# A change to a kernel

A Trainium2 kernel in raw Bass. Each change is traced through the code before it is run; then its result is given, and at the end why.

## The inputs

From the reference program:

~~~python
D_MODEL = 1024
BATCH = 1
SEQ = 1024
DEPTH = 2
DEC_BATCH = 1
DEC_SEQ = 32
PAST_LEN = 512
CHUNK = 64
Q_BLOCK = 128
N_PAIRS = DEPTH // 2
HEAD_DIM = 64
H_A = 4
DH_A = 64
A_W = H_A * 2 * DH_A
H_B = 8
B_LEFT = 8
REL_CLIP = 128
B_W = H_B * HEAD_DIM
H_C = 8
KV_C = 2
C_WINDOW = 128
C_LEFT = C_WINDOW // CHUNK
C_W = H_C * HEAD_DIM
C_KV = KV_C * HEAD_DIM
H_D = 8
D_W = H_D * HEAD_DIM
H_IDX = 4
D_IDX = 64
TOPK_MAX = 256
NUM_BUCKETS = 32
MAX_DISTANCE = 128
H_T5 = H_A + H_C + H_D
D_FF = -(-(8 * D_MODEL) // (3 * 256)) * 256
N_IN_EVEN = 3 * A_W + 3 * B_W
N_IN_ODD = C_W + 2 * C_KV + D_W + 2 * HEAD_DIM + H_IDX * D_IDX + D_IDX + H_IDX
D_MIX_EVEN = A_W + B_W
D_MIX_ODD = C_W + D_W
ALPHA = (2 * DEPTH) ** 0.25
BETA = (8 * DEPTH) ** -0.25
LN_EPS = 1e-5
NEG = -1e30
kernel_name = 'hybrid_chunk_streaming_encoder_step'
_drawn_inputs = setup_inputs
def setup_inputs(seed: int = 0) -> dict:
    key = jax.random.key(seed)
    ks = jax.random.split(key, 20)
    f32 = jnp.float32
    def nrm(k, shape, scale):
        return jax.random.normal(k, shape, f32) * scale
    b_win = min(B_LEFT * CHUNK, PAST_LEN)
    c_win = min(C_WINDOW, PAST_LEN)
    return {
        'x_prompt': nrm(ks[0], (BATCH, SEQ, D_MODEL), 1.0),
        'x_sample': nrm(ks[1], (DEC_BATCH, DEC_SEQ, D_MODEL), 1.0),
        'cache_a_kv': nrm(ks[2], (N_PAIRS, DEC_BATCH, PAST_LEN, 2, H_A, 2 * DH_A), 1.0),
        'cache_b_kv': nrm(ks[3], (N_PAIRS, DEC_BATCH, b_win, 2, H_B, HEAD_DIM), 1.0),
        'cache_c_kv': nrm(ks[4], (N_PAIRS, DEC_BATCH, c_win, 2, KV_C, HEAD_DIM), 1.0),
        'cache_d_kv': nrm(ks[5], (N_PAIRS, DEC_BATCH, PAST_LEN, 2, HEAD_DIM), 1.0),
        'cache_d_kidx': nrm(ks[6], (N_PAIRS, DEC_BATCH, PAST_LEN, D_IDX), 1.0),
        't5_table': nrm(ks[7], (NUM_BUCKETS, H_T5), 0.3),
        'w_in_even': nrm(ks[8], (N_PAIRS, D_MODEL, N_IN_EVEN), D_MODEL ** -0.5),
        'w_out_even': nrm(ks[9], (N_PAIRS, D_MIX_EVEN, D_MODEL), BETA * D_MIX_EVEN ** -0.5),
        'lambda_a': nrm(ks[10], (N_PAIRS, 4, DH_A), 0.1),
        'subln_a': 1.0 + nrm(ks[11], (N_PAIRS, 2 * DH_A), 0.02),
        'relb_b': nrm(ks[12], (N_PAIRS, 2 * REL_CLIP + 1, H_B), 0.3),
        'w_in_odd': nrm(ks[13], (N_PAIRS, D_MODEL, N_IN_ODD), D_MODEL ** -0.5),
        'w_out_odd': nrm(ks[14], (N_PAIRS, D_MIX_ODD, D_MODEL), BETA * D_MIX_ODD ** -0.5),
        'sinks_c': nrm(ks[15], (N_PAIRS, H_C), 0.5),
        'ln_g': 1.0 + nrm(ks[16], (DEPTH, 2, D_MODEL), 0.02),
        'ln_b': nrm(ks[17], (DEPTH, 2, D_MODEL), 0.02),
        'w_ffn_in': nrm(ks[18], (DEPTH, D_MODEL, 2 * D_FF), D_MODEL ** -0.5),
        'w_ffn_out': nrm(ks[19], (DEPTH, D_FF, D_MODEL), BETA * D_FF ** -0.5),
    }
def setup_inputs(seed=0):
    import zlib
    import numpy as np
    out = dict(_drawn_inputs(seed))
    spreads = {}
    factors = {'cache_b_kv': 3.058, 'subln_a': 23.114, 'relb_b': 8.0, 'sinks_c': 55.235}
    for name, (base, spread) in spreads.items():
        noise = np.random.default_rng([zlib.crc32(name.encode()), seed]).standard_normal(out[name].shape)
        drawn = base * np.exp(spread * noise) if base else spread * noise
        out[name] = __import__('jax').numpy.asarray(drawn.astype(out[name].dtype))
    for name, factor in factors.items():
        out[name] = (out[name] * factor).astype(out[name].dtype)
    return out
~~~

## The kernel

This version passes the check below. Parts that the changes do not touch are left out, as marked.

~~~python
import math
from contextlib import ExitStack
import numpy as np
import concourse.bass as bass
from concourse import mybir
F32 = mybir.dt.float32
F32R = mybir.dt.float32r
BF16 = mybir.dt.bfloat16
I32 = mybir.dt.int32
ALU = mybir.AluOpType
ACT = mybir.ActivationFunctionType
P = 128
D_MODEL, SEQ, DEC, PAST, DEPTH = 1024, 1024, 32, 512, 2
# ... lines 14 to 16 left out
NT = SEQ // P
D_FF = -(-(8 * D_MODEL) // (3 * 256)) * 256
GROUPS = D_FF // (2 * P)
HD = 64
ALPHA = (2 * DEPTH) ** 0.25
LN_EPS = 1e-5
NEG = -1e30
# ... lines 24 to 27 left out
H_A, H_B, H_C, H_D = 4, 8, 8, 8
# ... lines 29 to 32 left out
MAPS = 2
CACHE = {"A": PAST // P, "B": PAST // P, "C": 1, "D": PAST // P}
WINDOW = {"A": NT, "B": 5, "C": 2, "D": NT}
def tile_spec(kind, t):
    if t == NT:
        nk = CACHE[kind] * P + DEC
        return DEC, SEQ, SEQ, nk, (WINDOW[kind] - CACHE[kind] - 1) * P, NT
    j0 = max(0, t + 1 - WINDOW[kind])
    nk = (t + 1 - j0) * P
    return P, t * P, j0 * P, nk, WINDOW[kind] * P - nk, j0
# ... lines 43 to 57 left out
def add(*parts):
# ... lines 59 to 72 left out
EV_KINDS = "AAAABBBB"
EV_LAST = len(EV_KINDS) - 1
TILES = NT + 1
EV_STEPS = TILES * len(EV_KINDS)
EV_CHUNKS = [(0, 3 * P), (3 * P, 3 * P), (6 * P, T - 6 * P)]
# ... lines 78 to 88 left out
    kind = EV_KINDS[n // TILES]
    nk = tile_spec(kind, n % TILES)[3]
# ... lines 91 to 120 left out
OD_KINDS = "CCCCDDDD"
# ... lines 122 to 124 left out
OD_SEQ = [(g, t) for g in range(len(OD_KINDS)) for t in range(TILES)]
OD_POS = {key: n for n, key in enumerate(OD_SEQ)}
OD_C = OD_D * TILES
OD_UNITS = [("K", 0), ("C", 0), ("C", 1), ("K", 1), ("C", 2), ("KD", 0), ("C", 3), ("D", 0), ("D", 1), ("D", 2), ("D", 3)]
OD_HEAD = [(0, 0), (0, 1), (1, 0), (1, 1), (1, 2), (0, 2)]
OD_JOBS = OD_HEAD + [(u, c) for u in range(2, len(OD_UNITS)) for c in range(3)]
# ... lines 131 to 133 left out
OD_JOB_AT = {n: OD_P[u, c] for u, steps in OD_JOB_STEPS.items() for c, n in enumerate(steps)}
OD_HIGH_AT = {(n + 2 * c if u >= 8 else n): OD_P[u, c] for u, steps in OD_JOB_STEPS.items() for c, n in enumerate(steps)}
OD_STAGED = [p for p, (u, c) in enumerate(OD_JOBS) if OD_UNITS[u][0] != "C"]
OD_SPLIT = [p for p in OD_STAGED if OD_UNITS[OD_JOBS[p][0]][0] != "K"]
OD_PART = dict(units=len(OD_UNITS) + KB, jobs=len(OD_JOBS) + 3 * KB)
OD_QUERIES = [OD_UNITS.index((kind, OD_KINDS[:g].count(kind))) for g, kind in enumerate(OD_KINDS)]
# ... lines 140 to 142 left out
def od_blocks(n):
    g, t = OD_SEQ[n]
    nk = tile_spec(OD_KINDS[g], t)[3]
    blocks = [(m, j) for m in range(MAPS) for j in range(len(key_blocks(nk)))]
    return [blocks[a:a + 4] for a in range(0, len(blocks), 4)]
OD_OUT = {OD_POS[g, tiles[-1]] + 3: (g, k) for g in range(len(OD_KINDS)) for k, tiles in enumerate(TM_ALL)}
# ... lines 149 to 190 left out
def most_below(t):
    nk = tile_spec("D", t)[3]
# ... lines 193 to 197 left out
class At:
# ... lines 199 to 206 left out
    def after(self, part):
        return At(self.phase, self.i, add(self.skip, part))
def build(nc, io):
    ctx = ExitStack()
    with ctx:
        def sb(name, shape, dt=F32, stack=ctx):
            return stack.enter_context(nc.sbuf_tensor(name, shape, dt))
        def sem(name):
            return ctx.enter_context(nc.semaphore(name))
# ... lines 216 to 224 left out
        eps, zero, neg = sb("eps", [P, 1]), sb("zero", [P, 1]), sb("neg", [P, 1])
# ... lines 226 to 229 left out
        sinks, neg_sinks = sb("sinks", [P, H_C]), sb("neg_sinks", [P, H_C])
# ... lines 231 to 261 left out
        with ExitStack() as s:
            oBias0 = sb("oBias0", [P, MAPS * SEQ], stack=s)
            oStage = sb("oStage", [P, 2, 3 * P], stack=s)
            acc_s = sb("acc_s", [P, MASK_W], stack=s)
            cProbT = [sb("cProbT0", [P, 4, P], stack=s), None]
            sb("y_pad", [P, KB * T - MAPS * SEQ - 10 * P - MASK_W], stack=s)
            with ExitStack() as d:
                dProbT = sb("dProbT", [P, 2 * NT, P], stack=d)
                dBias1 = sb("dBias1", [P, MAPS * SEQ], stack=d)
# ... lines 271 to 284 stand in the diff
                QI = sb("QI", [P, 2, T], stack=d)
                KI = sb("KI", [P, SEQ + PAST + DEC], stack=d)
                IWT = sb("IWT", [HD + 4, T], stack=d)
                iw_tm = sb("iw_tm", [P, NT + 1, HD + 4], stack=d)
                ki_cache = sb("ki_cache", [P, PAST // P, HD], stack=d)
                rel_s = sb("rel_s", [P, 3, SEQ], stack=d)
# ... lines 291 to 315 left out
        ps = ctx.enter_context(nc.psum_tensor("ps", [P, 8, 512], F32))
        def index_bank(e):
            return ps[:, 1 + 2 * (e % 3):3 + 2 * (e % 3), :].rearrange("p a b -> p (a b)")
# ... lines 319 to 323 left out
        names = ["w_split", "d_done", "act_ev", "dve_ev", "t_done", "t_ev", "scores", "dve",
# ... lines 325 to 331 left out
                 "o_scores", "o_soft", "o_exps", "o_sink", "o_rcp", "o_pv", "o_onorm", "o_mask",
                 "o_t", "o_tev0", "o_tev1", "o_lo", "o_y", "o_kt", "o_hi", "o_chi", "o_oth", "o_dve",
                 "o_zero", "o_bok", "o_pool", "o_kst", "o_ost", "o_old", "o_res",
                 *(f"o_cache{k}" for k in range(3)),
                 *(f"{n}{k}" for n in ("e_vc", "e_bld", "o_bld") for k in range(2))]
        S = {n: sem(n) for n in names}
# ... lines 338 to 344 left out
        def unit_source(phase, i, n):
# ... lines 346 to 348 left out
            def rows(w, at):
# ... lines 350 to 363 left out
            if phase == "OD":
# ... lines 365 to 371 left out
                return cols(w_odd, {"C": P * b, "D": 768 + P * b, "KD": 1280}[what])
# ... lines 373 to 375 left out
            return rows(io["w_ffn_out"][l], i * (2 * P) + (n - 4) * P)
# ... lines 377 to 384 left out
        def x_group(g):
            t, half = g // 2, g % 2
            nq = P if t < NT else DEC
            src = ps[:, X_BANKS[g % 3], :].rearrange("p (j c) -> p j c", j=4)[:, :, 0:nq]
            return src, (slice(None), slice(4 * half, 4 * half + 4), slice(t * P, t * P + nq))
        def e_tbank(key):
            return ps[:, 4 + EV_T[key] % 2, :].rearrange("p (j c) -> p j c", j=4)
# ... lines 392 to 400 left out
        def e_prob(n, m):
            width = SEQ if EV_KINDS[n // TILES] == "A" else 5 * P
            return eProb[:, n % 2, m * width:(m + 1) * width]
        def e_bias(g, m):
            width = WINDOW[EV_KINDS[g]] * P
            return eBias[g % 2][:, m * width:(m + 1) * width]
        def e_out(n):
            return ps[:, 6, n % 4 * P:n % 4 * P + P]
        def e_job_bank(j):
            return ps[:, EV_HEAD_BANKS[e_pos(j) % 3] if j < TILES else 7, :]
# ... lines 411 to 423 left out
        def o_tbank(key):
            return ps[:, 4 + OD_T[key] % 2, :].rearrange("p (j c) -> p j c", j=4)
# ... lines 426 to 430 left out
            return BASE["OD"]["jobs"] + p
        def o_prob(n, m):
            return (cProb if OD_KINDS[OD_SEQ[n][0]] == "C" else dProb)[:, n % 2, m, :]
        def o_probT(n):
            return cProbT[n % 2] if OD_KINDS[OD_SEQ[n][0]] == "C" else dProbT
# ... lines 436 to 447 stand in the diff
        def o_job_bank(p):
            return ps[:, 0 if p == len(OD_HEAD) - 1 else 7, :]
        def o_staged(p):
            return oStage[:, OD_STAGED.index(p) % 2, :]
        def o_key_columns(u, c):
# ... lines 453 to 465 left out
        def _(sp):
# ... lines 467 to 476 left out
            def even_layer():
# ... lines 478 to 491 left out
                def load_bias_rows(q):
# ... lines 493 to 499 left out
                    width = WINDOW[kind] * P
                    for m in range(B_MAPS[kind]):
                        h = HEAD0[kind] + q % 4 * B_MAPS[kind] + m
                        for a in range(P // BIAS_ROWS):
                            at_row = P - 1 - BIAS_ROWS * a
                            src = rep[h:h + 1, at_row:at_row + BIAS_ROWS * (VEC - 1)].rearrange("a (p c) -> p (a c)", c=VEC - 1)
                            sp.dma_start(e_bias(q, m)[BIAS_ROWS * a:BIAS_ROWS * (a + 1), width - NEAR:width],
# ... lines 507 to 550 left out
                with nc.allow_non_contiguous_dma(reason="small per-feature vectors, once"):
                    sp.dma_start(subln[:, :], io["subln_a"].rearrange("a p -> p a")).then_inc(S["vec_ld"], 16)
                    sp.dma_start(sinks[:, :], io["sinks_c"].to_broadcast([P, H_C])).then_inc(S["vec_ld"], 16)
# ... lines 554 to 585 left out
            def odd_layer():
# ... lines 587 to 599 left out
                def load_bias_rows(q):
# ... lines 601 to 608 left out
                    width = WINDOW[kind] * P
# ... lines 610 to 620 left out
                def store_c(a):
                    rows_evicted(3 * a)
                    for dst, rows, t in ((io["new_c_prompt"], P, NT - 1), (io["new_c_sample"], DEC, NT + 1)):
                        sp.dma_start(dst[0, 0, :, :, a, :], oV[a][0:rows, t, :].rearrange("p (a d) -> p a d", a=2)).then_inc(S["o_kst"], 16)
# ... lines 625 to 708 left out
        def _(pool):
# ... lines 710 to 713 left out
            pool.memset(zero[:, :], 0.0).then_inc(S["setup_p"], 1)
            pool.memset(neg[:, :], NEG).then_inc(S["setup_p"], 1)
# ... lines 716 to 719 left out
            def split_unit(at, n):
# ... lines 721 to 734 left out
                zeros = view(zero[:, 0:1].to_broadcast([P, D_MODEL]))
                pool.tensor_tensor(view(WH[w][:, :]), raw, zeros, ALU.add).then_inc(S["w_split"], 1)
# ... lines 737 to 747 left out
            def even_layer():
# ... lines 749 to 752 left out
                steps = [0]
                def split(u):
# ... lines 755 to 761 left out
                    pool.tensor_tensor(WH[slot][:, :], raw, zero[:, 0:1].to_broadcast([P, D_MODEL]), ALU.add).then_inc(S["w_split"], 1)
                    pool.wait_ge(S["w_split"], n * 2 + 1)
                    pool.tensor_tensor(WL[slot][:, :], raw, WH[slot][:, :].bitcast(F32), ALU.subtract).then_inc(S["w_split"], 1)
                def settled(ins):
                    steps[0] += 1
                    ins.then_inc(S["e_pool"], 1)
                def mask(part, p0):
                    pool.wait_ge(S["e_pool"], steps[0])
                    z = zero[p0:p0 + HD, 0:1].to_broadcast([HD, HD])
                    n = neg[p0:p0 + HD, 0:1].to_broadcast([HD, HD])
                    settled(pool.tensor_tensor(part, z, n, ALU.add))
                def fill_bias(q):
                    kind = EV_KINDS[q]
                    width = WINDOW[kind] * P
                    pool.wait_ge(S[f"e_bld{q % 2}"], 16 * P // BIAS_ROWS * sum(B_MAPS[k] for k in EV_KINDS[q % 2:q + 1:2]))
                    for m in range(B_MAPS[kind]):
                        rows = e_bias(q, m)
                        if steps[0]:
                            pool.wait_ge(S["e_pool"], steps[0])
                        far = rows[:, width - NEAR:width - NEAR + 1].to_broadcast([P, width - NEAR])
                        settled(pool.tensor_tensor(rows[:, 0:width - NEAR], zero[:, 0:1].to_broadcast([P, width - NEAR]), far, ALU.add))
                        mask(rows[0:HD, width - HD:width], 0)
                        if kind == "B":
                            mask(rows[HD:P, 0:HD], HD)
                    pool.wait_ge(S["e_pool"], steps[0])
                    pool.sem_inc(S["e_bok"], 1)
                def residual(k):
                    pool.tensor_tensor(Y[:, k, :], Xh[:, k, :].bitcast(F32), Xl[:, k, :].bitcast(F32), ALU.add).then_inc(S["e_res"], 1)
# ... lines 790 to 807 left out
            def odd_layer():
                ln, d0 = At("LN1"), At("D0")
                steps = [0]
                def split(u):
# ... lines 812 to 819 left out
                    pool.tensor_tensor(WH[slot][:, :], raw, zero[:, 0:1].to_broadcast([P, D_MODEL]), ALU.add).then_inc(S["w_split"], 1)
                    pool.wait_ge(S["w_split"], n * 2 + 1)
                    pool.tensor_tensor(WL[slot][:, :], raw, WH[slot][:, :].bitcast(F32), ALU.subtract).then_inc(S["w_split"], 1)
                def settled(ins):
                    steps[0] += 1
                    ins.then_inc(S["o_pool"], 1)
                def mask(part, p0):
                    if steps[0]:
                        pool.wait_ge(S["o_pool"], steps[0])
                    z = zero[p0:p0 + HD, 0:1].to_broadcast([HD, HD])
                    n = neg[p0:p0 + HD, 0:1].to_broadcast([HD, HD])
                    settled(pool.tensor_tensor(part, z, n, ALU.add))
                def fill_bias(q):
                    kind = OD_KINDS[q]
                    width = WINDOW[kind] * P
                    pool.wait_ge(S[f"o_bld{q % 2}"], 16 * P // BIAS_ROWS * MAPS * (q // 2 + 1))
                    for m in range(MAPS):
                        rows = o_bias(q, m)
                        if width > NEAR:
                            pool.wait_ge(S["o_pool"], steps[0])
                            far = rows[:, width - NEAR:width - NEAR + 1].to_broadcast([P, width - NEAR])
                            settled(pool.tensor_tensor(rows[:, 0:width - NEAR], zero[:, 0:1].to_broadcast([P, width - NEAR]), far, ALU.add))
# ... lines 842 to 847 stand in the diff
                    pool.tensor_tensor(Y[:, k, :], Xh[:, k, :].bitcast(F32), Xl[:, k, :].bitcast(F32), ALU.add).then_inc(S["o_res"], 1)
                pool.wait_ge(S["ln_lo"], ln("ln_lo", 3))
                for a in range(2):
                    pool.memset(oV[a][:, NT + 1, :], 0.0).then_inc(S["o_zero"], 1)
                split(0)
                split(1)
# ... lines 854 to 899 left out
        def _(pe):
            def ready(at, n):
                pe.wait_ge(S["w_split"], at("units", n + 1) * 2)
            def three(out, w, k, hi, lo, first, last, rows=P):
                wh, wl = WH[w][:, k * P:k * P + rows], WL[w][:, k * P:k * P + rows]
# ... lines 905 to 907 left out
            def product(at, unit, n, c, rows=P):
                out = ps[0:rows, D_BANKS[(at.static("jobs") + n) % 3], 0:CH]
                for k in range(KB):
                    mm = three(out, slot(at, unit), k, Xh[:, k, c * CH:(c + 1) * CH],
                               Xl[:, k, c * CH:(c + 1) * CH], k == 0, k == KB - 1, rows)
# ... lines 913 to 915 left out
            def t_group(at, g, pieces):
# ... lines 917 to 919 left out
                bank = ps[:, T_BANKS[(at.static("tgroups") + g) % 2], :].rearrange("p (j c) -> p j c", j=4)
# ... lines 921 to 926 left out
            pe.matmul(ps[0:H_A + H_C + H_D, 4, 0:VEC], table[:, :], onehot[:, :], start=True, stop=True).then_inc(S["setup_t"], 1)
            for a in range(2):
                tr = pe.transpose(ps[0:H_B, 5, a * P:(a + 1) * P], relb[:, a, :], ident[:, :])
            tr.then_inc(S["setup_t"], 1)
            def even_layer():
                ev = At("EV")
                def x_transposes(c):
                    pe.wait_ge(x_loaded[c], 16 * 3)
                    for g in range(6 * c, 6 * c + 6):
# ... lines 936 to 939 left out
                        bank = ps[:, X_BANKS[g % 3], :].rearrange("p (j c) -> p j c", j=4)
# ... lines 941 to 965 left out
                def score(n, m):
                    g, t = n // TILES, n % TILES
                    nq, q0, k0, nk, _, _ = tile_spec(EV_KINDS[g], t)
# ... lines 969 to 980 left out
                    for a in range(0, nk, 512):
                        w = min(512, nk - a)
                        out = ps[0:nq, 2 * m + a // 512, 0:w]
# ... lines 984 to 1019 left out
                def row_transposes(what, q, c):
# ... lines 1021 to 1023 left out
                    for b, t in enumerate(key_tiles(EV_KINDS[q], c) if what == "k" else EV_TILES[c]):
                        rows, at = (DEC if t == NT else P), t * P - EV_CHUNKS[c][0]
# ... lines 1026 to 1113 left out
            def ffn(l):
# ... lines 1115 to 1128 left out
                def group(at, first):
# ... lines 1130 to 1140 left out
                    for j in range(3 * KB):
# ... lines 1142 to 1150 left out
                        for b in range(2):
                            mm = three(ps[:, j % 6, 0:CH], slot(at, 4 + b), m, Hh[:, b, c * CH:(c + 1) * CH],
# ... lines 1153 to 1158 left out
            def odd_layer():
# ... lines 1160 to 1163 left out
                def job(p, part):
                    u, c = OD_JOBS[p]
                    if part.start == 0:
                        if c == 0:
                            ready(od, u)
                        if p:
                            pe.wait_ge(S["o_kt"], p)
# ... lines 1171 to 1176 left out
                def index_scores(n):
                    t = INDEX_TILES[n]
                    nq, q0, k0, nk, _, _ = tile_spec("D", t)
# ... lines 1180 to 1189 left out
                def score(n, m):
                    g, t = OD_SEQ[n]
                    kind = OD_KINDS[g]
                    nq, q0, k0, nk, _, _ = tile_spec(kind, t)
                    back = 2 if kind == "C" else 1
                    if n >= back:
                        pe.wait_ge(S["o_soft"], MAPS * (n - back) + m + 1)
                    if m == 0 and t % 3 == 0:
                        p = OD_P[OD_QUERIES[g], t // 3]
                        if kind == "C":
                            pe.wait_ge(S["o_kt"], p + 1)
                        else:
                            pe.wait_ge(S["o_lo"], OD_SPLIT.index(p) + 1)
                    if m == 0 and t == 0 and kind == "C" and g % 2 == 0:
                        pe.wait_ge(S["o_hi"], OD_STAGED.index(OD_P[3 * (g // 2), 2]) + 1)
                    if m == 0 and t == NT:
                        sem, k = o_evicted(("cache", g // 2 if kind == "C" else 2, 0))
# ... lines 1207 to 1210 left out
                    if kind == "C":
                        h = slice(HD * m, HD * m + HD)
                        mm = pe.matmul(o_score(n, m)[0:nq, 0:nk], cQT[h, qs], oKT[g // 2][h, k0:k0 + nk], start=True, stop=True)
                    else:
# ... lines 1215 to 1217 left out
                        for a in range(0, nk, 512):
                            w = min(512, nk - a)
                            out = o_score(n, m)[0:nq, a:a + w]
# ... lines 1221 to 1227 left out
                def prob_transposes(n, k):
# ... lines 1229 to 1231 left out
                    for b, (m, j) in enumerate(od_blocks(n)[k]):
                        tr = pe.transpose(o_tbank(("p", n, k))[:, b, :], o_prob(n, m)[:, j * P:(j + 1) * P], ident[:, :])
                    tr.then_inc(S["o_t"], 1)
                def values(n, k):
                    g, t = OD_SEQ[n]
                    kind = OD_KINDS[g]
                    nk, v0 = tile_spec(kind, t)[3], tile_spec(kind, t)[5]
                    if k == 0:
                        if n:
                            pe.wait_ge(S["o_onorm"], n)
                        if t == 0:
                            for c in range(3):
                                sem, b = o_evicted(("kv", 3 * (g // 2) if kind == "C" else 5, c))
# ... lines 1245 to 1253 left out
                def row_transposes(u, c):
                    p = OD_P[u, c]
                    pe.wait_ge(S["o_kt"], p + 1)
                    bank_free(("kv", u, c))
                    for b, t in enumerate(EV_TILES[c]):
                        rows, at = (DEC if t == NT else P), t * P - EV_CHUNKS[c][0]
                        tr = pe.transpose(o_tbank(("kv", u, c))[0:rows, b, :], o_staged(p)[:, at:at + rows], ident[:, :])
                    tr.then_inc(S["o_t"], 1)
                def cache_transposes(i):
                    pe.wait_ge(S[f"o_cache{i}"], 32)
                    bank_free(("cache", i, 0))
                    rows = [oV[i][:, NT, 0:HD]] if i < 2 else [dV[:, NT + t, 0:HD] for t in range(PAST // P)]
                    for b, src in enumerate(rows):
# ... lines 1267 to 1281 left out
                            output_transposes(g, k)
                for n in range(N_IDX):
                    index_scores(n)
                    if n < len(OD_HEAD):
                        job(n, range(KB))
                pe.wait_ge(S["relu"], d0("relu", 4 * N_IDX))
# ... lines 1288 to 1293 stand in the diff
                    if n + 1 < OD_C:
                        score(n + 1, 0)
                        score(n + 1, 1)
                    if n:
                        prob_transposes(n - 1, 0)
                    if n in OD_JOB_AT:
# ... lines 1300 to 1327 left out
                for o in range(3 * KB):
# ... lines 1329 to 1334 left out
                    for k in range(KB):
                        mm = three(ps[:, EV_OUT_BANKS[o % 5], 0:CH], o_unit_slot(u), k, Xh[:, k, c * CH:(c + 1) * CH],
# ... lines 1337 to 1343 left out
            for n, (unit, c) in enumerate(D0_JOBS):
# ... lines 1345 to 1350 left out
                product(at, unit, n, c, rows=HD + 4 if unit == 2 else P)
# ... lines 1352 to 1362 left out
            for t in range(NT + 1):
                nq = P if t < NT else DEC
                pe.wait_ge(S["ln_x"], at("ln_x", KB * ((t * P + nq - 1) // CH + 1)))
                for half in range(2):
# ... lines 1367 to 1369 left out
                    bank = ps[:, 6 + n % 2, :].rearrange("p (j c) -> p j c", j=4)
# ... lines 1371 to 1374 left out
        def _(act):
# ... lines 1376 to 1381 left out
            def t_bank(at, g):
                return ps[:, T_BANKS[(at.static("tgroups") + g) % 2], :].rearrange("p (j c) -> p j c", j=4)
            def rows_out(at, g, tiles, dst, first, cols=P):
                act.wait_ge(S["t_done"], at("tgroups", g + 1))
                rows = DEC if tiles[0] == NT else P
                act.activation(dst[0:rows, first:first + len(tiles), :], t_bank(at, g)[0:rows, 0:len(tiles), 0:cols], ACT.Copy).then_inc(S["t_ev"], 1)
            def count_below(part):
                act.wait_ge(S["trial"], part + 1)
                for t in ACT_TILES:
                    n = INDEX_TILES.index(t)
                    nq, _, _, nk, _, _ = tile_spec("D", t)
# ... lines 1393 to 1403 left out
            act.activation(vec_t5[:, :], ps[0:H_A + H_C + H_D, 4, 0:VEC], ACT.Copy).then_inc(S["setup_a"], 1)
            def even_layer():
# ... lines 1406 to 1488 left out
                def exps(n):
# ... lines 1490 to 1492 left out
                    for m in range(MAPS):
                        pr = e_prob(n, m)[0:nq, 0:nk]
# ... lines 1495 to 1552 left out
            def layer_norm(phase, n, last=False):
                before(phase, "act", act)
                act.activation(warm[:, :], zero[:, :], ACT.Sqrt)
# ... lines 1556 to 1560 left out
                def deviation(c):
                    act.wait_ge(S["ln_mm"], at("ln_mm", LN_MM["var", c]))
                    act.activation(sd[:, cs[c]], ps[:, 2 * c + 1, 0:CH], ACT.Sqrt, bias=eps[:, :]).then_inc(S["ln_sd"], 1)
# ... lines 1564 to 1584 left out
            def ffn(l):
                def group(at, first):
                    for b in range(2):
                        for c in range(3):
                            act.wait_ge(S["d_done"], at("jobs", (2 * c if first and b == 0 else 6 * b + c) + 1))
                            act.activation(gate_s[:, b, c, :], ps[:, c, 0:CH], ACT.Silu).then_inc(S["gate"], 1)
# ... lines 1591 to 1598 left out
            def odd_layer():
                d0 = At("D0")
                own = [slice(0, HD), slice(HD, P)]
                def index_relu(n):
                    t = INDEX_TILES[n]
                    nq, _, _, nk, _, _ = tile_spec("D", t)
# ... lines 1605 to 1610 left out
                def job_copy(p):
# ... lines 1612 to 1615 left out
                    if what == "C":
                        act.wait_ge(S["d_done"], o_jobs(p + 1))
                        act.activation(cQT[:, first:first + n], src, ACT.Copy, scale=HD ** -0.5).then_inc(S["o_kt"], 1)
# ... lines 1619 to 1628 left out
                    act.activation(o_staged(p)[:, 0:n], src, ACT.Copy, scale=HD ** -0.5 if what == "D" else 1.0).then_inc(S["o_kt"], 1)
                def job_high(p):
# ... lines 1631 to 1633 left out
                    if what == "C":
                        return
                    src = o_staged(p)
                    act.wait_ge(S["o_kt"], p + 1)
# ... lines 1638 to 1683 left out
                    b = len(od_blocks(n)[k])
                    act.activation(o_probT(n)[:, 4 * k:4 * k + b, :], o_tbank(("p", n, k))[:, 0:b, :], ACT.Copy)\
                        .then_inc(o_evicted(("p", n, k))[0], 1)
                def exps(n):
                    g, t = OD_SEQ[n]
                    kind = OD_KINDS[g]
# ... lines 1690 to 1699 stand in the diff
                        ins.then_inc(S["o_sink"], 1)
                def output_rows(n):
                    g, t = OD_SEQ[n]
                    nq = DEC if t == NT else P
                    if g and t % 4 == 0:
                        act.wait_ge(S["o_t"], OD_T["o", g - 1, t // 4] + 1)
# ... lines 1706 to 1712 left out
                for n in range(N_IDX):
                    index_relu(n)
                    if n < len(OD_HEAD) - 1:
# ... lines 1716 to 1721 left out
                job_copy(len(OD_HEAD) - 1)
                job_high(len(OD_HEAD) - 1)
# ... lines 1724 to 1766 left out
            for n, (unit, c) in enumerate(D0_JOBS):
                act.wait_ge(S["d_done"], at("jobs", n + 1))
                src = ps[:, D_BANKS[(at.static("jobs") + n) % 3], 0:CH]
# ... lines 1770 to 1787 left out
            for t in range(NT + 1):
                nq = P if t < NT else DEC
                for half in range(2):
# ... lines 1791 to 1794 left out
                    act.activation(y_tm[0:nq, t % KB, 512 * half:512 * half + 512].rearrange("p (j c) -> p j c", j=4),
                                   ps[:, 6 + n % 2, :].rearrange("p (j c) -> p j c", j=4)[0:nq], ACT.Copy).then_inc(S["out_ev"], 1)
        @block.vector
        def _(dve):
# ... lines 1799 to 1820 left out
            def select_count(part):
                dve.wait_ge(S["trial"], part + 1)
                for t in DVE_TILES:
                    n = INDEX_TILES.index(t)
                    nq, _, _, nk, _, _ = tile_spec("D", t)
                    cols = slice(MASK_AT[t], MASK_AT[t] + nk)
                    step(dve.tensor_scalar(sel_mask[0:nq, cols], acc_s[0:nq, cols], trial[0:nq, n:n + 1].bitcast(F32),
                                           None, ALU.is_lt, ALU.add, accum_out=n_found[0:nq, n:n + 1]))
                settle()
            def select_tile(t):
                n = INDEX_TILES.index(t)
                nq, _, _, nk, _, _ = tile_spec("D", t)
                cols = slice(MASK_AT[t], MASK_AT[t] + nk)
                return n, nq, acc_s[0:nq, cols], sel_mask[0:nq, cols], run[0:nq, 0:nk], threshold[0:nq, n:n + 1].bitcast(F32)
            def select_exact(t):
# ... lines 1836 to 1843 left out
                step(dve.tensor_scalar(mask, acc, th, None, ALU.is_gt, ALU.add, accum_out=n_found[0:nq, n:n + 1]))
# ... lines 1845 to 1852 left out
            def select_mask(t):
# ... lines 1854 to 1863 left out
                dve.scalar_tensor_tensor(out=mask, in0=acc, scalar=th, in1=cs, op0=ALU.is_lt, op1=ALU.add).then_inc(S["o_mask"], 1)
# ... lines 1865 to 1868 left out
            dve.tensor_copy(vec_b[:, P - 1:VEC], ps[0:H_B, 5, 0:2 * P]).then_inc(S["setup_v"], 1)
# ... lines 1870 to 1872 left out
            for n in range(2):
                dve.tensor_tensor_reduce(lam_j[:, :], lam_in[:, 2 * n, :], lam_in[:, 2 * n + 1, :], 1.0, 0.0,
                                         ALU.mult, ALU.add, lam_s[:, n:n + 1]).then_inc(S["setup_v"], 1)
                dve.wait_ge(S["setup_v"], 3 + n)
            def even_layer():
                own = [slice(0, HD), slice(HD, P)]
                steps = [0]
                def link(ins):
                    steps[0] += 1
                    ins.then_inc(S["e_dve"], 1)
                    dve.wait_ge(S["e_dve"], steps[0])
# ... lines 1884 to 1888 left out
                def map_weight():
# ... lines 1890 to 1892 left out
                    dve.tensor_scalar(neg_lam[:, :], lam_s[:, 4:5], -LAM_INIT, None, ALU.add).then_inc(S["setup_v"], 1)
# ... lines 1894 to 1899 left out
                def maxima(n):
                    g, t = n // TILES, n % TILES
                    kind = EV_KINDS[g]
                    nq, _, _, nk, b0, _ = tile_spec(kind, t)
                    if t == 0:
                        dve.wait_ge(S["e_bok"], g + 1)
                    for m in range(MAPS):
# ... lines 1907 to 1911 left out
                        dve.tensor_tensor_reduce(e_prob(n, m)[0:nq, 0:nk],
                                                 ps[0:nq, 2 * m:2 * m + 2, :].rearrange("p a b -> p (a b)")[:, 0:nk],
                                                 e_bias(g, 0 if kind == "A" else m)[0:nq, b0:b0 + nk], -1.0, -NEG,
                                                 ALU.add, ALU.min, eNm[0:nq, t, m:m + 1]).then_inc(S["e_soft"], 1)
                def weights(n):
# ... lines 1917 to 1920 left out
                    if EV_KINDS[g] == "A":
# ... lines 1922 to 1924 left out
                        dve.scalar_tensor_tensor(out=e_prob(n, 0)[0:nq, 0:nk], in0=e_prob(n, 1)[0:nq, 0:nk],
                                                 scalar=eRr[0:nq, t, 1:2], in1=e_prob(n, 0)[0:nq, 0:nk],
                                                 op0=ALU.mult, op1=ALU.add).then_inc(S["e_probs"], 1)
                def normed(g):
                    dve.wait_ge(S["e_rms"], g + 1)
                    rows = eSsq[:, g % 2, :]
# ... lines 1931 to 1936 left out
                def job_low(j):
# ... lines 1938 to 1943 left out
                    if i < 3:
                        for m in range(MAPS):
                            for a, w, col in e_key_columns(c):
                                keys = eK[q % 2][:, m, col:col + w]
                                ins = dve.tensor_tensor(keys[own[1]], src[own[m], a:a + w], keys[own[0]].bitcast(F32), ALU.subtract)
                    else:
                        for m in range(MAPS):
                            for half in range(2):
                                ins = dve.tensor_tensor(eQL[own[half], m, first:first + n], src[own[m], 0:n],
                                                        eQH[own[m], m, first:first + n].bitcast(F32), ALU.subtract)
                    ins.then_inc(S["e_lo"], 1)
                def cache_low(q):
                    dve.wait_ge(S["e_chi"], q + 1)
                    bank = e_tbank(("cache", q, 0)).rearrange("p j c -> p (j c)")
                    for m in range(MAPS):
                        keys = eK[q % 2][:, m, SEQ:SEQ + PAST]
                        ins = dve.tensor_tensor(keys[own[1]], bank[own[m]], keys[own[0]].bitcast(F32), ALU.subtract)
                    ins.then_inc(e_evicted(("cache", q, 0))[0], 1)
                def output_low(g, k):
# ... lines 1963 to 1965 left out
                    if EV_KINDS[g] == "A":
                        ins = dve.scalar_tensor_tensor(out=low, in0=src, scalar=subln[:, 0:1], in1=high.bitcast(F32),
                                                       op0=ALU.mult, op1=ALU.subtract)
                    else:
                        ins = dve.tensor_tensor(low, src, high.bitcast(F32), ALU.subtract)
# ... lines 1971 to 2001 left out
                for o in range(3 * KB):
# ... lines 2003 to 2005 left out
                    dve.scalar_tensor_tensor(out=Y[:, m, cs], in0=Y[:, m, cs], scalar=ALPHA, in1=ps[:, EV_OUT_BANKS[o % 5], 0:CH],
                                             op0=ALU.mult, op1=ALU.add).then_inc(S["e_y"], 1)
                end_phase()
            even_layer()
            def layer_norm(phase, n, last=False):
# ... lines 2011 to 2015 left out
                def centred(c):
                    dve.wait_ge(S["ln_mm"], at("ln_mm", LN_MM["mean", c]))
                    dve.tensor_tensor(yc[:, :, cs[c]], Y[:, :, cs[c]], all_blocks(ps[:, 2 * c, 0:CH]), ALU.subtract).then_inc(S["ln_yc"], 1)
# ... lines 2019 to 2041 left out
            def ffn(l):
                def group(at, first):
                    for b in range(2):
                        for c in range(3):
# ... lines 2046 to 2048 left out
                            dve.tensor_tensor(hid_f[:, b, cs], ps[:, 3 + c, 0:CH], gate_s[:, b, c, :], ALU.mult).then_inc(S["hid"], 1)
                            dve.wait_ge(S["hidh"], at("hidh", 3 * b + c + 1))
                            dve.tensor_tensor(Hl[:, b, cs], hid_f[:, b, cs], Hh[:, b, cs].bitcast(F32), ALU.subtract).then_inc(S["hidl"], 1)
                    for j in range(3 * KB):
# ... lines 2053 to 2055 left out
                        if first:
                            ins = dve.scalar_tensor_tensor(out=Y[:, m, cs], in0=xf[:, m, cs], scalar=ALPHA, in1=ps[:, j % 6, 0:CH],
                                                           op0=ALU.mult, op1=ALU.add)
                        else:
                            ins = dve.tensor_tensor(Y[:, m, cs], ps[:, j % 6, 0:CH], Y[:, m, cs], ALU.add)
# ... lines 2061 to 2065 left out
            def odd_layer():
                own = [slice(0, HD), slice(HD, P)]
                steps = [0]
                def link(ins):
                    steps[0] += 1
                    ins.then_inc(S["o_dve"], 1)
                    dve.wait_ge(S["o_dve"], steps[0])
                def maxima(n):
                    g, t = OD_SEQ[n]
                    kind = OD_KINDS[g]
                    nq, _, _, nk, b0, _ = tile_spec(kind, t)
                    if t == 0:
                        dve.wait_ge(S["o_bok"], g + 1)
                    for m in range(MAPS):
                        dve.wait_ge(S["o_scores"], MAPS * n + m + 1)
                        dve.memset(carry[0:1, MAPS * t + m:MAPS * t + m + 1], 0.0)
                        if n >= 2 and m == 0:
# ... lines 2083 to 2097 stand in the diff
                    if p not in OD_SPLIT:
                        return
                    u, c = OD_JOBS[p]
                    first, n = EV_CHUNKS[c]
                    src = o_staged(p)
                    dve.wait_ge(S["o_hi"], OD_STAGED.index(p) + 1)
                    for m in range(MAPS):
                        if OD_UNITS[u][0] == "D":
                            ins = dve.tensor_tensor(dQH[own[1 - m], m, first:first + n], src[own[m], 0:n],
                                                    dQH[own[m], m, first:first + n].bitcast(F32), ALU.subtract)
                        else:
                            for at, w, col in o_key_columns(u, c):
                                ins = dve.tensor_tensor(dKL[own[m], col:col + w], src[own[0], at:at + w],
                                                        dKK[own[0], col:col + w].bitcast(F32), ALU.subtract)
                    ins.then_inc(S["o_lo"], 1)
                def cache_low():
                    dve.wait_ge(S["o_chi"], 1)
                    bank = o_tbank(("cache", 2, 0)).rearrange("p j c -> p (j c)")
                    for m in range(MAPS):
                        ins = dve.tensor_tensor(dKL[own[m], SEQ:SEQ + PAST], bank[own[0]], dKK[own[0], SEQ:SEQ + PAST].bitcast(F32), ALU.subtract)
# ... lines 2118 to 2121 left out
                    src = o_tbank(("o", g, k)).rearrange("p j c -> p (j c)")[:, 0:low.shape[1]]
                    dve.tensor_tensor(low, src, high.bitcast(F32), ALU.subtract).then_inc(o_evicted(("o", g, k))[0], 1)
                def side(n):
                    for what, g, k in od_side(n):
                        if what == "cache" and g == 2:
                            cache_low()
# ... lines 2128 to 2133 stand in the diff
                        weights(n - 1)
                    if 1 <= n <= OD_C:
                        side(n - 1)
                    if n - 1 in OD_HIGH_AT:
                        job_low(OD_HIGH_AT[n - 1])
                    if n >= OD_C:
# ... lines 2140 to 2157 left out
                for o in range(3 * KB):
# ... lines 2159 to 2161 left out
                    dve.scalar_tensor_tensor(out=Y[:, m, cs], in0=Y[:, m, cs], scalar=ALPHA, in1=ps[:, EV_OUT_BANKS[o % 5], 0:CH],
                                             op0=ALU.mult, op1=ALU.add).then_inc(S["o_y"], 1)
# ... lines 2164 to 2168 left out
            steps = [0]
            def link(ins):
                steps[0] += 1
                ins.then_inc(S["dve"], 1)
                dve.wait_ge(S["dve"], at("dve", steps[0]))
            dve.wait_ge(S["t_ev"], at("tgroups", 3))
            for n, t in enumerate(INDEX_TILES):
                nq, _, _, nk, _, _ = tile_spec("D", t)
                acc = acc_s[0:nq, MASK_AT[t]:MASK_AT[t] + nk]
                for h in range(4):
# ... lines 2179 to 2184 left out
                    else:
                        dve.scalar_tensor_tensor(out=acc, in0=rel, scalar=w, in1=acc, op0=ALU.mult, op1=ALU.add).then_inc(S["acc"], 1)
                    dve.wait_ge(S["acc"], at("acc", e + 1))
                if t < NT:
                    link(dve.memset(acc_s[0:HD, MASK_AT[t] + nk - HD:MASK_AT[t] + nk], NEG))
            assert steps[0] == D0_PART["dve"]
# ... lines 2191 to 2194 left out
def t5_onehot():
# ... lines 2196 to 2198 left out
    steps = half - exact
    large = np.array([exact + sum(int(v) ** steps * exact ** k >= exact ** steps * MAX_DIST ** k
                                  for k in range(1, steps + 1)) if v else 0 for v in n])
# ... lines 2202 to 2228 left out
~~~

## The check

Each version is built for the chip and then run in the instruction-level simulator with its race detector on. The run must end, and the outputs must be finite and agree with the reference within bounds. A version can fail by a data race, a semaphore race, a deadlock, NaN or inf, wrong values, a read of memory that it has not written, or a refusal by the build. The simulator fills memory that was never written with NaN and refuses most reads of bytes that still belong to an earlier tile.

## Change 1, to the kernel above

~~~diff
--- before.py
+++ after.py
@@ -271,14 +271,14 @@
                 dProb = sb("dProb", [P, 2, MAPS, SEQ], stack=d)
             with ExitStack() as d:
                 oKT, oV = [None] * 2, [None] * 2
-                cProb = sb("cProb", [P, 2, MAPS, 2 * P], stack=d)
+                cProb = sb("cProb", [P, 2, MAPS, 2 * P + 1], stack=d)
                 cProbT[1] = sb("cProbT1", [P, 4, P], stack=d)
                 for a in (1, 0):
                     oV[a] = sb(f"oV{a}", [P, NT + 2, P], stack=d)
                 cQT = sb("cQT", [P, T], stack=d)
                 for a in range(2):
                     oKT[a] = sb(f"oKT{a}", [P, SEQ + P + DEC], stack=d)
-                cBias1 = sb("cBias1", [P, MAPS * 2 * P], stack=d)
+                cBias1 = sb("cBias1", [P, MAPS * (2 * P + 1)], stack=d)
             sb("odd_pad", [P, 2 * NT * P + MAPS * SEQ + 2 * MAPS * SEQ], stack=s)
             run = sb("run", [P, SEQ], stack=s)
             with ExitStack() as d:
@@ -436,12 +436,12 @@
         def o_values(g):
             return oV[g // 2] if OD_KINDS[g] == "C" else dV
         def o_bias(g, m):
-            width = WINDOW[OD_KINDS[g]] * P
+            width = WINDOW[OD_KINDS[g]] * P + (OD_KINDS[g] == "C")
             rows = oBias0 if g % 2 == 0 else (cBias1 if OD_KINDS[g] == "C" else dBias1)
             return rows[:, m * width:(m + 1) * width]
         def o_score(n, m):
             if OD_KINDS[OD_SEQ[n][0]] == "C":
-                return ps[:, 2 * m + n % 2, :]
+                return ps[:, 2 * m + n % 2, 2 * P - min(2 * P, tile_spec("C", OD_SEQ[n][1])[3]):2 * P + 1]
             return ps[:, 2 * m:2 * m + 2, :].rearrange("p a b -> p (a b)")
         def o_out(n):
             return ps[:, 6, n % 4 * P:n % 4 * P + P]
@@ -842,6 +842,9 @@
                         mask(rows[0:HD, width - HD:width], 0)
                         if kind == "C":
                             mask(rows[HD:P, 0:HD], HD)
+                            h = MAPS * q + m
+                            pool.wait_ge(S["o_pool"], steps[0])
+                            settled(pool.tensor_tensor(rows[:, width:width + 1], zero[:, 0:1], sinks[:, h:h + 1], ALU.add))
                     pool.wait_ge(S["o_pool"], steps[0])
                     pool.sem_inc(S["o_bok"], 1)
                 def residual(k):
@@ -1288,6 +1291,7 @@
                 for c in range(3):
                     row_transposes(0, c)
                 cache_transposes(0)
+                pe.wait_ge(S["o_dve"], 1)
                 for m in range(MAPS):
                     score(0, m)
                 for n in range(OD_C):
@@ -1690,10 +1694,10 @@
                     nq, nk = tile_spec(kind, t)[0], tile_spec(kind, t)[3]
                     for m in range(MAPS):
                         act.wait_ge(S["o_soft"], MAPS * n + m + 1)
-                        pr = o_prob(n, m)[0:nq, 0:nk]
+                        pr = o_prob(n, m)[0:nq, 0:nk + (kind == "C" and t < NT)]
                         act.activation(pr, pr, ACT.Exp, bias=oNm[0:nq, t, m:m + 1], scale=-1.0,
                                        accum_out=oSm[0:nq, t, m:m + 1]).then_inc(S["o_exps"], 1)
-                    if kind == "C":
+                    if kind == "C" and t == NT:
                         for m in range(MAPS):
                             h = MAPS * g + m
                             ins = act.activation(oRr[0:nq, t, m:m + 1], sinks[0:nq, h:h + 1], ACT.Exp, bias=oNm[0:nq, t, m:m + 1])
@@ -2083,15 +2087,16 @@
                             dve.wait_ge(S["o_t"], OD_T["p", n - 2, len(od_blocks(n - 2)) - 1] + 1)
                             dve.memset(carry[32:33, MAPS * t + m:MAPS * t + m + 1], 0.0)
                         h = MAPS * g + m
-                        dve.tensor_tensor_reduce(o_prob(n, m)[0:nq, 0:nk], o_score(n, m)[0:nq, 0:nk],
-                                                 o_bias(g, m)[0:nq, b0:b0 + nk], -1.0, neg_sinks[0:nq, h:h + 1] if kind == "C" else -NEG,
+                        w = nk + (kind == "C" and t < NT)
+                        dve.tensor_tensor_reduce(o_prob(n, m)[0:nq, 0:w], o_score(n, m)[0:nq, 0:w],
+                                                 o_bias(g, m)[0:nq, b0:b0 + w], -1.0, neg_sinks[0:nq, h:h + 1] if kind == "C" else -NEG,
                                                  ALU.add, ALU.min, oNm[0:nq, t, m:m + 1]).then_inc(S["o_soft"], 1)
                 def weights(n):
                     g, t = OD_SEQ[n]
                     nq = tile_spec(OD_KINDS[g], t)[0]
                     dve.wait_ge(S["o_exps"], MAPS * (n + 1))
-                    if OD_KINDS[g] == "C":
-                        dve.wait_ge(S["o_sink"], n + 1)
+                    if OD_KINDS[g] == "C" and t == NT:
+                        dve.wait_ge(S["o_sink"], g + 1)
                         link(dve.tensor_tensor(oSm[0:nq, t, :], oSm[0:nq, t, :], oRr[0:nq, t, :], ALU.add))
                     dve.reciprocal(oRc[0:nq, t, :], oSm[0:nq, t, :]).then_inc(S["o_rcp"], 1)
                 def job_low(p):
@@ -2128,6 +2133,8 @@
                         elif what == "o":
                             output_low(g, k)
                 dve.wait_ge(S["stores"], At("D0")("stores", 32))
+                dve.wait_ge(S["o_kt"], len(OD_HEAD))
+                link(dve.memset(ps[:, 0:4, 2 * P:2 * P + 1], 0.0))
                 for n in range(OD_STEPS):
                     maxima(n)
                     if n:
~~~

### Trace

1. The hunks in order:
   - `cProb` gains one column per map and slot, and `cBias1` gains two columns.
   - `o_bias` uses width 257 for C. `o_score` for C becomes a slice of bank `2 * m + n % 2` that ends after column 256.
   - Pool adds a write of the sink into bias column 256.
   - PE waits for `o_dve` 1 before `score(0, m)`.
   - ACT exponentiates `nk + 1` columns for C with t < 8, and keeps the separate sink exponent only at t = 8.
   - DVE `maxima` uses width `w`, and `weights` waits `o_sink` at `g + 1` for t = 8 only.
   - DVE zeroes column 256 of banks 0 to 3 after `o_kt` 6.

2. Space comes first. The C stack was 1024 + 512 + 2560 + 1056 + 2368 + 512 = 8032 floats. It becomes 8038. `odd_pad` is 2048 + 2048 + 4096 = 8192 floats, so `run` is not reached, even if each start is rounded by a few words.

3. Shifting moves the aliases with the D buffers. Without rounding, `cProb` is 0..1027, `cProbT1` 1028..1539, `oV1` 1540..2819, `oV0` 2820..4099, `cQT` 4100..5155, `oKT0` 5156..6339, `oKT1` 6340..7523 and `cBias1` 7524..8037. The pad's sum implies `dProbT` 0..2047, `dBias1` 2048..4095 and `dProb` 4096..8191. Formerly `oV0` ended exactly at 4096. Now its last four columns lie under slot 0 of `dProb`.

4. Does step n = 36, the first D tile, overwrite a live `oV0` tail? PE reads `oV0` for groups 0 and 1, up to n = 17. Those reads precede `score(36, 0)` on PE, and DVE waits `o_scores` before writing. The other reader is `store_c(0)`, a DMA of `oV[a][0:rows, NT + 1, :]`, which includes those four columns. The Trainium skill on DMA says that only the completion semaphore proves a DMA finished. The DMA increments `o_kst`, and its waits are in left-out lines. DVE's `o_bok` 5 wait at t = 0 follows Pool's wait on the SP loads for q = 4, so an SP wait on `o_kst` before those loads would order it. The printed lines neither show it nor exclude it. This stays an open risk.

5. Other aliases under `dProb` follow. `cQT` and `oKT1` are last read by `score(35, m)`. PE issues that before the first D score, and matmuls complete in order. `cBias1` is last read by `maxima(35)` on DVE itself. Slot 1 is first written at n = 37, after PE's scores have waited on later `o_soft` counts. These close.

6. Score geometry:
   - At t = 0, nk = 128, so the slice is 128:257. The matmul fills 128:256, and w = 129 reads through 256. The bias is `b0` = 128 to 257.
   - At t = 4, nk = 256 and the slice is 0:257 with bias 0:257.
   - At t = 8, nk = 160, the slice is 96:257, and the matmul and read cover 96:256. `b0` = 0 and w = 160, so no sink column is taken.
   
   All operands stay inside one bank of 512 floats.

7. Does the PSUM zero survive? Scores write only up to column 255 with `start=True`. The Trainium skill on PSUM states that this clears bits, not data, and that unwritten bytes remain readable. C transposes use banks 4 and 5, outputs bank 6, and later jobs bank 7. D scores begin after the last C step in `OD_SEQ`. The zero persists through n = 35.

8. Is the memset ordered with earlier users? Index scores use banks 1 to 6, and job 5 uses bank 0. ACT performs every `index_relu` and then `job_copy(5)`, whose increment makes `o_kt` 6. ACT is strict FIFO, so this wait covers both kinds of reader and, through them, the PE writes. PE then waits `o_dve` 1 before the new scores, and `link` makes DVE wait for its own memset. No bank is shared in time here.

9. Could the waits form a cycle? DVE needs six job copies. PE issues jobs 0 to 5 in the index loop, before the new wait. The memset needs no C score. The printed chain is acyclic; DVE work left out before it already had to finish before `maxima(0)`.

10. Sink arithmetic: the reduction output is -(0 + sink), with initial minimum -sink. Exp with scale -1 and bias `oNm` gives exp(sink - max), added once by `accum_out`. At t = 8 the old path adds it once. `h = MAPS * q + m` runs 0 to 7 over the C groups. Values and accounting agree.

11. `o_sink` counts: its increment is outside the inner m loop, so each C group adds one. The waits at n = 8, 17, 26 and 35 ask for 1, 2, 3 and 4. `o_dve` increments fall in number, but `steps[0]` is local and counts the new memset first. These match.

12. Pool's new add has SBUF operands of one column, and it waits `o_pool` before and is settled before `o_bok`. SP's bias destination is masked with local width 256, so column 256 is not masked. Are `sinks` loaded? The load increments `vec_ld` in the even layer. Pool's odd layer waits `ln_lo` from a later phase. The engine computing `neg_sinks` and its `vec_ld` wait are left out, so the transitive order is plausible rather than printed.

13. Does the extra probability column leak? Transposes take columns `j * P:(j + 1) * P` up to 256 at most, never column 256. At n = 8, columns 160:256 of slot 0 were written at n = 6. No unwritten bytes enter.

14. The forecast is a pass with reserve. The riskiest new access in the arithmetic is the PSUM sink column, closed by `dve.wait_ge(S["o_kt"], len(OD_HEAD))` together with PE's `o_dve` wait. The remaining danger is a data race between the store of the `oV0` tail and `dProb`, followed by the sinks load on Pool. Neither is established by a printed line.

Verdict before the run: it passes the check (chance of passing: 66 in 100).

### Result

The version passed the check. It also gave the right result on a Trainium2 chip.

## Why change 1 passed

A near version failed with a data race:

~~~text
PsumBankConflict: PSUM bank conflict (core 0): PE WRITE(ps) and the earlier DVE WRITE(ps) both use PSUM bank 0, partitions 0-31, and nothing orders them: the earlier instruction is DVE instruction #1426 and engine PE is only synchronized with DVE instructions through #1425.
Prior Instruction I-17850 : DVE Memset wait:S[o_kt]>=6 out=[dt.float32@ps_set+256:[[4096, 128], [512, 4]]] mode=Const constant=0  update:S[o_dve]++1
[cut]
~~~

From that version to this one:

~~~diff
--- before.py
+++ after.py
@@ -1292,4 +1292,5 @@
                     row_transposes(0, c)
                 cache_transposes(0)
+                pe.wait_ge(S["o_dve"], 1)
                 for m in range(MAPS):
                     score(0, m)
~~~

The sink column is a zero that DVE writes into column 256 of banks 0 to 3: `link(dve.memset(ps[:, 0:4, 2 * P:2 * P + 1], 0.0))`. PE soon writes scores into the same banks. `score(0, 0)` fills columns 128 to 255 of bank 0, so the bytes are disjoint, but the bank and the quadrants are shared. The Trainium skill on PSUM says such a pair must be guarded by bank and quadrant, not by address.

Earlier users are closed by `dve.wait_ge(S["o_kt"], len(OD_HEAD))`. Later users need `pe.wait_ge(S["o_dve"], 1)`. The score's own `o_soft` wait starts only at `n >= back`, which is 2 for C, so steps 0 and 1 have no other printed wait on DVE after the memset. From step 2 on, `o_soft` comes from reductions that follow the memset.

The near version lacks only the PE wait. Its message names I-17850, the DVE memset at `ps_set+256` with step 512 and count 4, against a PE write in bank 0, with PE synchronized one DVE instruction too early. The PE instruction is not named; it is likely `score(0, 0)`.

The zero then lasts: C scores end at column 255, and unwritten bytes of a `start=True` bank keep their data.

The trace in hindsight. The forecast was right. Step 8 decided it, with both waits around the memset, helped by step 7 on the survival of the zero. The recounts hold: 8032 and 8038 floats, `oV0` at 2820 to 4099, `o_sink` 1 to 4 at n = 8, 17, 26 and 35.

Step 4 (the `store_c` tail under `dProb`) and step 12 (the sinks load before Pool reads it) rested on left-out lines. The passing run with the race detector found no fault at either. For the sinks load, the wait on `vec_ld` remains unprinted. Steps 3 and 4 also assume an allocation without rounding.

To carry over. When a change presets an unused column of PSUM banks that matmuls are about to write, check order by bank and quadrant on both sides of the preset, above all for the first steps, where the usual wait on a previous step is skipped.
